# A change to a kernel

A Trainium2 kernel in raw Bass. Each change is traced through the code before it is run; then its result is given, and at the end why.

## The inputs

From the reference program:

~~~python
D_MODEL = 1024
BATCH = 1
SEQ = 256
DEPTH = 1
D_FF = 2816
A_HEADS = 8
A_HEAD_DIM = 64
A_WIDTH = A_HEADS * A_HEAD_DIM
MOBA_BLOCK = 256
MOBA_TOPK = 3
Q_CHUNK = 64
G_GROUPS = 8
G_CHUNK = 128
G_WIDTH = 512
G_GROUP_DIM = G_WIDTH // G_GROUPS
IN_WIDTH = 3 * A_WIDTH + 2 * G_WIDTH
N_BRANCHES = 2
EPS = 1e-6
N_META = 16
NORM_EPS = 1e-6
HG_HEADS = 8
HG_DK = D_MODEL // HG_HEADS
HG_DV = D_MODEL // HG_HEADS
HG_WIDTH = HG_HEADS * HG_DK
HG_CHUNK = 16
MLA_HEADS = 8
QK_NOPE = 128
QK_ROPE = 64
V_HEAD = 128
Q_LORA = 256
KV_LORA = 256
ROPE_THETA = 10000.0
ATTN_BLOCK = 128
FFN_HIDDEN = ((8 * D_MODEL + 3 * 256 - 1) // (3 * 256)) * 256
IN_SIZES = (HG_WIDTH, HG_WIDTH, HG_WIDTH, HG_WIDTH,
            Q_LORA, KV_LORA, QK_ROPE,
            D_MODEL, D_MODEL)
IN_COLS = sum(IN_SIZES)
_drawn_inputs = setup_inputs
def setup_inputs(seed=0):
    out = dict(first_inputs(seed))
    for name, value in second_inputs(seed + 1).items():
        if name != "x":
            out[name + "_2"] = value
    return out
def setup_inputs(seed=0):
    import zlib
    import numpy as np
    out = dict(_drawn_inputs(seed))
    spreads = {}
    factors = {'gmlp_ln_g': 6.617,
     'gmlp_ln_b': 8.0,
     'b_gate': 8.0,
     'b_gate_2': 8.0,
     'lb_logits_2': 16.969,
     'hg_norm_g_2': 26.184,
     'q_a_norm_g_2': 8.0,
     'kv_a_norm_g_2': 8.0,
     'mix_post_g_2': 3.463,
     'ffn_pre_g_2': 3.474,
     'ffn_post_g_2': 16.215}
    for name, (base, spread) in spreads.items():
        noise = np.random.default_rng([zlib.crc32(name.encode()), seed]).standard_normal(out[name].shape)
        drawn = base * np.exp(spread * noise) if base else spread * noise
        out[name] = __import__('jax').numpy.asarray(drawn.astype(out[name].dtype))
    for name, factor in factors.items():
        out[name] = (out[name] * factor).astype(out[name].dtype)
    return out
~~~

## The kernel

This version passes the check below. Parts that the changes do not touch are left out, as marked.

~~~python
from contextlib import ExitStack
import numpy as np
import concourse.bass as bass
from concourse import mybir
F32 = mybir.dt.float32
F32R = mybir.dt.float32r
ALU = mybir.AluOpType
ACT = mybir.ActivationFunctionType
AX_X = mybir.AxisListType.X
P = 128
D = 1024
DC = D // P
SEQ = 256
META = 16
L2 = SEQ + META
X_ROW = 320
WARM_UP = 8
X0 = META
FF = 2816
PAIRS = FF // 256
# ... lines 21 to 24 left out
GG, GC, GW = 8, 128, 512
# ... lines 26 to 28 left out
QL = 256
MLA_SCALE = float(NOPE + ROPE) ** -0.5
LEVELS = [0, 1, 2, 4, 8, 16, 32, 64]
RING = 3
SLAB = 2048
FFN_SLABS = 3 * PAIRS
N_FFN = [0, FFN_SLABS + 26, 2 * FFN_SLABS + 26 + 43]
# ... lines 36 to 42 left out
VEC = {}
_at = 0
for _name, _k in VEC_ROWS:
    VEC[_name] = _at
    _at += _k
NVEC = _at
# ... lines 49 to 65 left out
    return tab
SEMS = """
slab_used hi_ready lo_ready slab0_in hi0_ready lo0_ready hi1_ready lo1_ready
# ... lines 69 to 75 stand in the diff
SEMS1 = """
gelu_done gsig_done s1_mm s1_masked s1_biased exp1_done p1_ready p1_T p1_copied pv1_mm attn_hi attn_lo
ln_stats vln_ready mixed_mm gm_ready gm_hi gm_lo merged1 merged1b half_done m_hi m_lo
# ... lines 79 to 86 left out
def program(nc, a, vec_d, id_d, tab_d, out):
    ctx = ExitStack()
    with ctx:
# ... lines 90 to 95 left out
        ps = ctx.enter_context(nc.psum_tensor("ps", [P, 8, 512], F32))
        stage = sb("stage", [P, RING, SLAB], F32)
        w_hi = sb("w_hi", [P, RING, SLAB], F32R)
        w_lo = sb("w_lo", [P, RING, SLAB], F32R)
        small = sb("small", [P, 96], F32)
        x_hi = sb("x_hi", [P, DC, X_ROW], F32R)[:, :, 0:L2]
        x_lo = sb("x_lo", [P, DC, X_ROW], F32R)[:, :, 0:L2]
# ... lines 103 to 106 left out
        sq = sb("sq", [P, DC, SEQ], F32)
        ar = sb("ar", [P, 17408], F32)
        tab = sb("tab", [P, TAB], F32)
        ident = sb("ident", [P, P], F32)
        vec = sb("vec", [P, NVEC], F32)
        gfp = sb("gfp", [P, DC], F32)
        lb = sb("lb", [P, 6, DC], F32)
        ones = sb("ones", [P, P], F32)
        eps = sb("eps", [P, 1], F32)
        pick = sb("pick", [P, 63], F32)
        ss = sb("ss", [P, 2, L2], F32)
# ... lines 118 to 122 left out
        def view(at, *dims):
            n = int(np.prod(dims))
            v = ar[:, at:at + n]
            if len(dims) == 1:
                return v
            names = "abcd"[:len(dims)]
            return v.rearrange("p (" + " ".join(names) + ") -> p " + " ".join(names),
                               **dict(zip(names, dims)))
# ... lines 131 to 141 stand in the diff
        def pair(v):
            return v.rearrange("p (c t) -> p c t", c=2)
        qT, kT = view(2048, 4, SEQ), view(3072, 4, SEQ)
        V1 = view(4096, NT, AW)
        uT = view(5120, 4, SEQ)
# ... lines 147 to 150 left out
        wsT = view(15360, GG, GC)
# ... lines 152 to 155 left out
        meta = sb("meta", [P, 2, DC, META], F32)
# ... lines 157 to 205 left out
        def up(n, it, per=6):
# ... lines 207 to 210 left out
        def mixer1_act(act, split_hi, input_hi):
# ... lines 212 to 224 left out
            def attn_hi(g):
                act.wait_ge(s["pv1_mm"], g + 1)
                nc.scalar.activation(a_hi[:, 2 * g:2 * g + 2, :].rearrange("p c t -> p (c t)"), ps[:, 4, :],
                                     ACT.Copy).then_inc(s["attn_hi"], 1)
            for i in range(26):
                if i == 21:
                    for half in range(2):
                        act.wait_ge(s["merged1b"], half + 1)
                        nc.scalar.activation(x_hi[:, 4 + 2 * half:6 + 2 * half, X0:], pair(tC[:, 512 * half:512 * half + 512]),
                                             ACT.Copy).then_inc(s["m_hi"], 1)
                if i == 25:
                    input_hi(a_hi, vec[:, VEC["ffn2_norm"]:], 8, [3])
                split_hi(n + i + 3)
                if i == 19:
                    act.wait_ge(s["merged1"], 1)
                    nc.scalar.activation(x_hi[:, 0:4, X0:], tA.rearrange("p (c t) -> p c t", c=4), ACT.Copy).then_inc(s["m_hi"], 1)
# ... lines 241 to 246 stand in the diff
                if i == 9:
                    attn_hi(0)
                if i == 10:
# ... lines 250 to 262 left out
                if i == 15:
                    act.wait_ge(s["gm_ready"], 1)
                    nc.scalar.activation(a_hi[:, 4:8, :], tA.rearrange("p (c t) -> p c t", c=4), ACT.Copy).then_inc(s["gm_hi"], 1)
                if i == 17:
                    for c in range(16):
                        act.wait_ge(s["evac"], 10 + c // 2 + 1)
                        nc.scalar.activation(gates[:, c, :], gates[:, c, :], ACT.Sigmoid,
                                             bias=vec[:, VEC["b_gate"] + c:VEC["b_gate"] + c + 1]).then_inc(s["gsig_done"], 1)
        def mixer1_dve(dve, split_lo, seq, input_lo, residual, inverse):
            n = N_MIX1
            bc2 = rstd[:, 0, X0:].unsqueeze(1).to_broadcast([P, 2, SEQ])
# ... lines 274 to 279 stand in the diff
                    dve.wait_ge(s["p1_T"], 4)
                m0 = mask[:, L2 - P:].unsqueeze(1).to_broadcast([P, 2, P])
                m1 = mask[:, L2 - SEQ:].unsqueeze(1).to_broadcast([P, 4, SEQ])
                for b in range(2):
                    nc.vector.scalar_tensor_tensor(out=S1[:, 2 * b:2 * b + 2, 0:P],
                                                   in0=ps[:, 6 + b, 0:SEQ].rearrange("p (h k) -> p h k", h=2),
                                                   scalar=AD ** -0.5, in1=m0, op0=ALU.mult, op1=ALU.add).then_inc(s["s1_masked"], 1)
                nc.vector.scalar_tensor_tensor(out=S1[:, :, P:], in0=ps[:, 4:6, :].rearrange("p b (h k) -> p (b h) k", h=2),
                                               scalar=AD ** -0.5, in1=m1, op0=ALU.mult, op1=ALU.add).then_inc(s["s1_masked"], 1)
# ... lines 289 to 299 left out
            def attn_lo(g):
                dve.wait_ge(s["attn_hi"], g + 1)
                nc.vector.tensor_tensor(a_lo[:, 2 * g:2 * g + 2, :].rearrange("p c t -> p (c t)"), ps[:, 4, :],
                                        a_hi[:, 2 * g:2 * g + 2, :].rearrange("p c t -> p (c t)").bitcast(F32),
                                        ALU.subtract).then_inc(s["attn_lo"], 1)
# ... lines 305 to 310 left out
            def layer_norm_apply():
                dve.wait_ge(s["std_ready"], 4)
                nc.vector.reciprocal(small[:, 60:62], small[:, 58:60]).then_inc(s["rstd_ready"], 1)
# ... lines 314 to 334 left out
            for i in range(26):
# ... lines 336 to 338 left out
                    nc.vector.tensor_tensor(dst, acc(i), bc2, ALU.mult).then_inc(s["evac"], 1)
# ... lines 340 to 345 left out
                elif i < 8:
                    nc.vector.tensor_tensor(uT[:, 2 * (i - 6):2 * (i - 5), :], acc(i), bc2, ALU.mult).then_inc(s["evac"], 1)
                elif i < 18:
                    nc.vector.tensor_tensor(gates[:, 2 * (i - 10):2 * (i - 9), :], acc(i), bc2, ALU.mult).then_inc(s["evac"], 1)
                elif i < 22:
# ... lines 351 to 355 left out
                        nc.vector.tensor_tensor((tA, tB, tC)[i - 18], y, gt, ALU.mult).then_inc(s["evac"], 1)
                    if i == 20:
                        merged_lo(0, 0, 4)
                    if i == 21:
                        dve.wait_ge(s["evac"], 21)
                        for half in range(2):
# ... lines 362 to 368 left out
                            nc.vector.tensor_tensor(tC[:, v], tC[:, v], tD[:, v], ALU.add).then_inc(s["merged1b"], 1)
# ... lines 370 to 372 left out
                else:
# ... lines 374 to 376 left out
                    dve.wait_ge(s["h_new"], 8 + i - 22 + 1)
                    input_lo(i - 22, vec[:, VEC["ffn2_norm"]:], 16, (a_hi, a_lo))
                if i == 6:
                    group_probs(0)
                if i == 21:
# ... lines 382 to 387 stand in the diff
                    attn_lo(0)
                if i == 10:
# ... lines 390 to 396 left out
                if i == 15:
                    spatial_gate()
                    dve.wait_ge(s["gm_hi"], 1)
                    nc.vector.tensor_tensor(a_lo[:, 4:8, :], tA.rearrange("p (c t) -> p c t", c=4),
                                            a_hi[:, 4:8, :].bitcast(F32), ALU.subtract).then_inc(s["gm_lo"], 1)
        def mixer2_act(act, split_hi, load_table):
# ... lines 403 to 409 left out
            for i in range(43):
                if i < 2:
                    src, sqs, dst, g = ((cq, cq_sq, a_hi[:, 0:2, :], "q_a_norm_g_2"), (ckv, ckv_sq, kv_part(a_hi), "kv_a_norm_g_2"))[i]
                    act.wait_ge(s["evac"], E2 + i + 1)
                    nc.scalar.activation(sqs, src, ACT.Square).then_inc(s["csq_done"], 1)
                    for c in range(2):
                        k = VEC[g] + c
                        nc.scalar.activation(dst[:, c, :], src[:, c, :], ACT.Copy, scale=vec[:, k:k + 1]).then_inc(s["ac_hi"], 1)
                if 35 <= i < 39:
                    j = i - 35
                    act.wait_ge(s["merged2"], j + 1)
                    nc.scalar.activation(x_hi[:, 2 * j:2 * j + 2, X0:], pair(mT[:, j % 2, :]), ACT.Copy).then_inc(s["m2_hi"], 1)
                if i >= 39:
# ... lines 423 to 427 left out
                    for c in range(2):
                        k = VEC["mix_post_g_2"] + 2 * j + c
                        nc.scalar.activation(mg[:, 2 * j + c, :], mixer_out(j)[:, c, :], ACT.Copy,
                                             scale=vec[:, k:k + 1]).then_inc(s["mg_done"], 1)
# ... lines 432 to 604 left out
                            nc.vector.tensor_tensor(dst, acc(j, w), bc(R2[:, L2 - w:], 2), ALU.mult).then_inc(s["evac"], 1)
# ... lines 606 to 616 left out
                    nc.vector.tensor_tensor(k_pe, ps[:, 7, 0:L2], R2, ALU.mult).then_inc(s["evac"], 1)
                elif i in (3, 4, 9, 10):
                    j = i - 3 if i < 5 else i - 7
                    nc.vector.tensor_tensor(q2[:, 2 * j:2 * j + 2, :], acc(i, SEQ), bc(R2[:, X0:], 2), ALU.mult).then_inc(s["evac"], 1)
# ... lines 621 to 625 left out
                    nc.vector.tensor_tensor(q_pe[:, 2 * j:2 * j + 2, :], pair(ps[:, 12 - i, :]), bc(r_q, 2), ALU.mult).then_inc(s["evac"], 1)
# ... lines 627 to 638 left out
                    nc.vector.tensor_tensor(kn[:, 4 * j:4 * j + 2, :], ps[:, k:k + 2, 0:L2], bc(r_kv, 2), ALU.mult).then_inc(s["evac"], 1)
                elif 11 <= i < 15:
                    j = i - 11
                    nc.vector.tensor_tensor(f2[:, 2 * j:2 * j + 2, :], acc(i, L2), bc(R2, 2), ALU.mult).then_inc(s["evac"], 1)
                elif 15 <= i < 19:
                    j = i - 15
                    nc.vector.tensor_tensor(gB[:, 2 * j:2 * j + 2, :], acc(i, SEQ), bc(R2[:, X0:], 2), ALU.mult).then_inc(s["evac"], 1)
                elif 19 <= i < 23:
                    j = i - 19
                    nc.vector.tensor_tensor(hiT[:, 2 * j:2 * j + 2, :], acc(i, L2), bc(R2, 2), ALU.mult).then_inc(s["evac"], 1)
# ... lines 649 to 651 left out
                    nc.vector.tensor_tensor(yb[:, 2 * j:2 * j + 2, :], acc(i, SEQ), gB[:, 2 * j:2 * j + 2, :], ALU.mult).then_inc(s["evac"], 1)
# ... lines 653 to 656 left out
                    nc.vector.tensor_tensor(hgs[:, 2 * j:2 * j + 2, :], acc(i, SEQ), bc(R2[:, X0:], 2), ALU.mult).then_inc(s["evac"], 1)
                elif 31 <= i < 35:
                    j = i - 31
                    nc.vector.tensor_tensor(gA[:, 2 * j:2 * j + 2, :], acc(i, SEQ), bc(R2[:, X0:], 2), ALU.mult).then_inc(s["evac"], 1)
# ... lines 661 to 666 left out
                    nc.vector.tensor_tensor(m, acc(i, SEQ), gA[:, 2 * j:2 * j + 2, :], ALU.mult).then_inc(s["evac"], 1)
# ... lines 668 to 732 left out
                nc.vector.tensor_tensor(hb, hb, v, ALU.add).then_inc(s["h_new"], 1)
# ... lines 734 to 739 left out
        def _(sp):
# ... lines 741 to 793 left out
            q0, f0, i0, g0, cq0, ckv0, kpe0 = 0, 1024, 2048, 3072, 4096, 4096 + QL, 4096 + 2 * QL
# ... lines 795 to 819 left out
        def _(pool):
            chain = [0]
            def seq(ins):
                chain[0] += 1
                ins.then_inc(s["pool_chain"], 1)
                pool.wait_ge(s["pool_chain"], chain[0])
            def sum_squares(dst, src, done, base, chunks=DC):
                pool.wait_ge(s[done], base + 1)
                seq(nc.gpsimd.tensor_tensor(dst, src[:, 0, :], src[:, 1, :], ALU.add))
                for c in range(2, chunks):
                    if c % 2 == 0:
                        pool.wait_ge(s[done], base + c // 2 + 1)
                    last = nc.gpsimd.tensor_tensor(dst, dst, src[:, c, :], ALU.add)
                    if c < chunks - 1:
                        seq(last)
                last.then_inc(s["ss_ready"], 1)
            ssx = ss[:, 0, X0:]
# ... lines 837 to 839 left out
            nc.gpsimd.memset(ones[:], 1.0 / D).then_inc(s["ones_ready"], 1)
            sum_squares(ssx, sq, "sq_done", 0, DC - 2)
            pool.wait_ge(s["ws_loaded"], 16)
# ... lines 843 to 856 stand in the diff
            nc.gpsimd.tensor_tensor(vg, vg, ln_b.unsqueeze(1).to_broadcast([P, NT, GW]), ALU.add).then_inc(s["vln_ready"], 1)
            pool.wait_ge(s["evac"], 20)
            nc.gpsimd.tensor_tensor(tA, tA, tB, ALU.add).then_inc(s["merged1"], 1)
            pool.wait_ge(s["mean_done"], 2)
            sum_squares(ssx, sq, "sq_done", 8)
            pool.wait_ge(s["mean_done"], 3)
# ... lines 863 to 867 left out
            for part, (v, sw, cos, sin) in enumerate(((k_pe, k_sw, tab[:, T_COS:T_COS + L2], tab[:, T_SIN:T_SIN + L2]),
# ... lines 869 to 878 left out
                nc.gpsimd.tensor_tensor(v, v, sw, ALU.add).then_inc(s["rope_done"], 1)
                pool.wait_ge(s["rope_done"], part + 1)
            pool.wait_ge(s["rstd_ready"], 7)
            pool.wait_ge(s["xlo_done"], 32)
# ... lines 883 to 896 left out
        def _(act):
# ... lines 898 to 903 left out
            def split_hi(n, it=None):
# ... lines 905 to 909 left out
                if it is None and n in (N_MIX2 + 5, N_MIX2 + 6):
# ... lines 911 to 913 left out
                    last.then_inc(s["hi_ready"], 1)
# ... lines 915 to 920 left out
                nc.scalar.activation(o, i, ACT.Copy).then_inc(s["hi_ready"], 1)
            def squares(b):
                nc.scalar.activation(sq[:, 2 * b:2 * b + 2, :], h[:, 2 * b:2 * b + 2, :], ACT.Square).then_inc(s["sq_done"], 1)
            def input_hi(dst, g, base, bs=range(4), late=False):
                for b in bs:
                    act.wait_ge(s["h_new"], base + b + 1)
                    for c in (2 * b, 2 * b + 1):
                        nc.scalar.activation(dst[:, c, :], h[:, c, :], ACT.Copy, scale=g[:, c:c + 1]).then_inc(s["xhi_done"], 1)
                    if not late:
                        squares(b)
            def root(mean, src, dst=std[:, 0, X0:], loaded=False):
                if not loaded:
                    load_table(ACT.Sqrt)
                act.wait_ge(s["mean_done"], mean)
                nc.scalar.activation(dst, src, ACT.Sqrt, bias=eps[:]).then_inc(s["std_ready"], 1)
            def ffn(f, lookahead=True):
                n, J0 = N_FFN[f], PAIRS * f
                def gate(J, m, it=None):
                    if J == J0:
                        split_hi(m + 3, it)
                    act.wait_ge(s["gate_scaled"], up(J + 1, it, 2))
                    nc.scalar.activation(ga_a, ga_s, ACT.Silu).then_inc(s["silu_done"], 1)
                    if J > J0:
                        split_hi(m + 3, it)
                def hidden(J, m, it=None, pf=True):
                    act.wait_ge(s["hidden"], up(J + 1, it, 2))
                    if not (f == 0 and J < 2 and it is None):
                        act.wait_ge(s["slab_used"], up(m - 1, it))
                    nc.scalar.activation(hidden_part(f, 0, J), pair(hid), ACT.Copy).then_inc(s["hid_hi_done"], 1)
                    if pf:
# ... lines 951 to 960 stand in the diff
                        gate(J0 + 1 + b, n + 2 + 3 * b, it)
                        hidden(J0 + 1 + b, n + 3 + 3 * b, it)
                        split_hi(n + 4 + 3 * b + 3, it)
                if not lookahead:
                    last = n + FFN_SLABS - 1
                    for j in (PAIRS - 2, PAIRS - 1):
                        m = n + 3 * j - 1
                        gate(J0 + j, m)
                        hidden(J0 + j, m + 1, pf=m + 4 <= last)
                        if m + 5 <= last:
                            split_hi(m + 5)
# ... lines 972 to 994 stand in the diff
            split_hi(N_MIX1 + 2)
            root(2, ps[:, 4, 0:SEQ])
            root(2, token_means(), rcol[:, 0, 0:2], loaded=True)
            mixer1_act(act, split_hi, input_hi)
# ... lines 999 to 1016 left out
            for c in range(2):
                act.wait_ge(s[("h_first", "h_new")[c]], (1, 17)[c])
                nc.scalar.activation(a_hi[:, c, :], h[:, c, :], ACT.Copy, scale=g[:, c:c + 1]).then_inc(s["xhi_done"], 1)
# ... lines 1020 to 1029 left out
            for b in range(4):
# ... lines 1031 to 1035 left out
                nc.scalar.activation(sq[:, 2 * b:2 * b + 2, :].rearrange("p c t -> p (c t)"), ps[:, 4 + b, :],
                                     ACT.Square).then_inc(s["ysq_done"], 1)
                for c in range(2):
                    nc.scalar.activation(yg[:, 2 * b + c, :], ps[:, 4 + b, SEQ * c:SEQ * c + SEQ], ACT.Copy,
                                         scale=pg[:, 2 * b + c:2 * b + c + 1]).then_inc(s["yg_done"], 1)
            root(7, token_means(), rcol[:, 0, 0:2], loaded=True)
        @block.vector
        def _(dve):
            chain = [0]
            def seq(ins):
                chain[0] += 1
                ins.then_inc(s["dve_chain"], 1)
                dve.wait_ge(s["dve_chain"], chain[0])
            def split_lo(n, it=None):
                if it is None and n >= N_ALL:
                    return
                dve.wait_ge(s["hi_ready"], up(n + 1, it))
                if it is None and n in (N_MIX2 + 5, N_MIX2 + 6):
                    for los, his, src in zip(q_parts(w_lo, n), q_parts(w_hi, n), q_parts(stage, n)):
                        for o, b, i in zip(los, his, src):
                            last = nc.vector.tensor_tensor(o, i, b.bitcast(F32), ALU.subtract)
                    last.then_inc(s["lo_ready"], 1)
                    return
                if it is None and n == N_MIX2 + 2:
                    o, b = (v[:, n % RING, 0:D].rearrange("p (k two c) -> p k two c", k=DC, two=2) for v in (w_lo, w_hi))
                    i = wview(stage, n, DC, ROPE).unsqueeze(2).to_broadcast([P, DC, 2, ROPE])
                else:
                    o, b, i = (v[:, n % RING, 0:slab_words(n)] for v in (w_lo, w_hi, stage))
                nc.vector.tensor_tensor(o, i, b.bitcast(F32), ALU.subtract).then_inc(s["lo_ready"], 1)
            def input_lo(b, g, base, dst=(x_hi[:, :, X0:], x_lo[:, :, X0:]), chunks=(0, 1)):
                for c in (2 * b + j for j in chunks):
                    dve.wait_ge(s["xhi_done"], base + c + 1)
                    nc.vector.scalar_tensor_tensor(out=dst[1][:, c, :], in0=h[:, c, :], scalar=g[:, c:c + 1],
                                                   in1=dst[0][:, c, :].bitcast(F32), op0=ALU.mult,
                                                   op1=ALU.subtract).then_inc(s["xlo_done"], 1)
            def inverse(k, dst=rstd[:, 0, X0:], src=std[:, 0, X0:]):
                dve.wait_ge(s["std_ready"], k)
                nc.vector.reciprocal(dst, src).then_inc(s["rstd_ready"], 1)
# ... lines 1074 to 1086 stand in the diff
                    nc.vector.tensor_tensor(pair(up_s), ps[:, 6:8, 0:SEQ] if first else pair(ps[:, 2 + J % 2, :]), bc2,
                                            ALU.mult).then_inc(s["up_scaled"], 1)
                    dve.wait_ge(s["up_scaled"], up(J + 1, it, 2))
                    dve.wait_ge(s["silu_done"], up(J + 1, it, 2))
                    nc.vector.tensor_tensor(hid, ga_a, up_s, ALU.mult).then_inc(s["hidden"], 1)
                    dve.wait_ge(s["hidden"], up(J + 1, it, 2))
                    dve.wait_ge(s["hid_hi_done"], up(J + 1, it, 2))
                    nc.vector.tensor_tensor(hidden_part(f, 1, J), pair(hid), hidden_part(f, 0, J).bitcast(F32),
                                            ALU.subtract).then_inc(s["hid_lo_done"], 1)
                    if pf:
                        split_lo(m + 3, it)
                inverse(rstd_count)
                dve.wait_ge(s["rstd_ready"], rstd_count)
                gate(J0, n, first=True)
                hidden(J0, n + 1, first=f > 0)
                loops = (PAIRS - 1) // 2 if lookahead else (PAIRS - 3) // 2
                with dve.Fori(0, loops) as it:
                    for b in range(2):
                        gate(J0 + 1 + b, n + 2 + 3 * b, it)
                        hidden(J0 + 1 + b, n + 3 + 3 * b, it)
                        split_lo(n + 4 + 3 * b + 3, it)
# ... lines 1108 to 1115 left out
            def residual(b, scale, y=None):
                hb = h[:, 2 * b:2 * b + 2, :]
                nc.vector.scalar_tensor_tensor(out=hb, in0=pair(ps[:, 4 + b, :]) if y is None else y, scalar=scale, in1=hb,
                                               op0=ALU.mult, op1=ALU.add).then_inc(s["h_new"], 1)
# ... lines 1120 to 1131 left out
            def ffn_residual(f, g, base, after=None):
                n = N_FFN[f]
                for b in range(4):
                    if b < 3:
                        dve.wait_ge(s["y_bank"], 3 * f + b + 1)
                    else:
                        dve.wait_ge(s["slab_used"], n + FFN_SLABS)
                    residual(b, 0.5)
                    if after is not None and b:
# ... lines 1141 to 1193 stand in the diff
            seq(nc.vector.tensor_tensor(lb[:, 1, :], l0, lb[:, 0, :], ALU.subtract))
# ... lines 1195 to 1201 stand in the diff
            mixer1_dve(dve, split_lo, seq, input_lo, residual, inverse)
            ffn(1, 5)
            ffn_residual(1, gfp, 24, add_squares2)
# ... lines 1205 to 1210 left out
            for i in range(NT):
                for b in range(2):
                    dve.wait_ge(s["yg_T"], 1)
                    o = out_tok[:, i, 512 * b:512 * b + 512]
                    nc.vector.scalar_tensor_tensor(out=o, in0=ps[:, 2 * i + b, :], scalar=rcol[:, 1, i:i + 1], in1=o,
                                                   op0=ALU.mult, op1=ALU.add).then_inc(s["out_copied"], 1)
        @block.tensor
        def _(pe):
# ... lines 1219 to 1222 left out
            def slab_ready(n, it=None):
                pe.wait_ge(s["lo_ready"], up(n + 1, it))
            def feature_slab(n, outs, src=(x_hi[:, :, X0:], x_lo[:, :, X0:]), it=None, parts_base=None, parts="xlo_done", counts=range(1, DC + 1)):
                if n == 0:
                    pe.wait_ge(s["lo0_ready"], 1)
                else:
                    slab_ready(n, it)
# ... lines 1230 to 1236 stand in the diff
                            last = products(outs[c], wh[:, k, P * c:P * c + P], wl[:, k, P * c:P * c + P],
                                            src[0][:, k, :], src[1][:, k, :], k == 0, k == DC - 1, skip=True)
                    last.then_inc(s["slab_used"], 1)
# ... lines 1240 to 1245 left out
            def second_slab(outs, src, mean):
                wh, wl = wview(w_hi, 1, DC), wview(w_lo, 1, DC)
                for c in range(2):
                    if c == 0:
                        pe.wait_ge(s["lo1_ready"], 1)
                    else:
                        slab_ready(1)
                    for k in range(DC):
                        if c == 1 and k == 2:
                            mean()
                        last = products(outs[c], wh[:, k, P * c:P * c + P], wl[:, k, P * c:P * c + P],
                                        src[0][:, k, :], src[1][:, k, :], k == 0, k == DC - 1)
                last.then_inc(s["slab_used"], 1)
            def first_slabs(n, outs, srcs, base, mean):
                def part(j, ks):
                    slab_ready(n + j)
                    wh, wl = wview(w_hi, n + j, DC), wview(w_lo, n + j, DC)
                    for k in ks:
                        pe.wait_ge(s["xlo_done"], base + k + 1)
# ... lines 1265 to 1268 left out
                for k in range(0, DC - 2, 2):
                    part(0, (k, k + 1))
                    part(1, (k, k + 1))
# ... lines 1272 to 1278 stand in the diff
                hh, hl = hidden_part(f, 0, J), hidden_part(f, 1, J)
                order = [(k, m) for m in range(DC) for k in range(2)] if last_one else [(k, m) for k in range(2) for m in range(DC)]
# ... lines 1281 to 1287 stand in the diff
            def halves(bank):
                return [ps[:, bank, 0:SEQ], ps[:, bank, SEQ:2 * SEQ]]
            def mean_mm(k, o, width=SEQ):
                pe.wait_ge(s["ss_ready"], k)
                return nc.tensor.matmul(o, ones[:], ss[:, 0, X0:], start=True, stop=True)
            def turn(src, done):
                for i in range(NT):
# ... lines 1295 to 1309 stand in the diff
                pe.wait_ge(s[squares_done], 4)
                nc.tensor.matmul(o, ones[:], sq[:, DC - 2, :], start=False, stop=False)
                nc.tensor.matmul(o, ones[:], sq[:, DC - 1, :], start=False, stop=True).then_inc(s["mean_done"], 1)
            def token_sums(k, squares_done):
                pe.wait_ge(s["ss_ready"], k)
                pe.wait_ge(s[squares_done], 4)
                for i in range(NT):
                    for j, v in enumerate((ss[:, 0, X0:], sq[:, DC - 2, :], sq[:, DC - 1, :])):
                        last = nc.tensor.matmul(ps[:, 4, SEQ + 2 * i:SEQ + 2 * i + 2], v[:, P * i:P * i + P], ones[:, 0:2],
                                                start=j == 0, stop=j == 2)
                last.then_inc(s["mean_done"], 1)
# ... lines 1321 to 1350 stand in the diff
                down_slab(f, n + FFN_SLABS - 1, J0 + PAIRS - 1, last_one=True)
            def token_slab(n, outs):
                slab_ready(n)
                wh, wl = wview(w_hi, n, DC), wview(w_lo, n, DC)
# ... lines 1355 to 1369 left out
            def mixer1():
                n = N_MIX1
                def scores(g):
                    pe.wait_ge(s["evac"], 4)
                    for c2 in range(2):
# ... lines 1375 to 1379 left out
                        for half in range(2):
                            r = AD * half
# ... lines 1382 to 1387 stand in the diff
                        for j in range(3):
                            last = nc.tensor.transpose(ps[:, 4 + o, P * j:P * j + P], S1[:, o, P * j:P * j + P], ident[:])
# ... lines 1390 to 1408 left out
                def mean():
# ... lines 1410 to 1413 left out
                    last.then_inc(s["mean_done"], 1)
                x = (x_hi[:, :, X0:], x_lo[:, :, X0:])
                first_slabs(n, [[ps[:, b, 0:SEQ] for b in (0, 1)], [ps[:, b, 0:SEQ] for b in (2, 3)]], [x, x], 8, mean)
                for i in range(2, 26):
# ... lines 1418 to 1420 left out
                    outs = [ps[:, k, 0:SEQ], ps[:, k + 1, 0:SEQ]]
# ... lines 1422 to 1429 left out
                            pe.wait_ge(s["gm_lo"], 1)
                        branch_slab(n + i, 4 * (i % 2), k)
# ... lines 1432 to 1439 stand in the diff
                    if i == 9:
                        attend(0)
# ... lines 1442 to 1593 left out
                    nc.tensor.matmul(ps[:, 5, 0:L2], ones[:], ss[:, 1, :], start=True, stop=True).then_inc(s["mean_done"], 1)
# ... lines 1595 to 1731 left out
~~~

## The check

Each version is built for the chip and then run in the instruction-level simulator with its race detector on. The run must end, and the outputs must be finite and agree with the reference within bounds. A version can fail by a data race, a semaphore race, a deadlock, NaN or inf, wrong values, a read of memory that it has not written, or a refusal by the build. The simulator fills memory that was never written with NaN and refuses most reads of bytes that still belong to an earlier tile.

## Change 1, to the kernel above

~~~diff
--- before.py
+++ after.py
@@ -69,7 +69,7 @@
 x_loaded0 x_loaded1 vec_loaded id_loaded tab_loaded ws_loaded gm_loaded meta_loaded store_done
 vec_T x_T meta_T ws_T vec_ready ones_ready gfp_ready ws_masked ws_T_copied lb_exp lb_ready meta_T_copied meta_hi meta_lo
 h_new xhi_done xlo_done sq_done ss_ready mean_done std_ready rstd_ready
-y_bank y_zeroed gate_scaled silu_done up_scaled hidden hid_hi_done hid_lo_done evac
+y_bank gate_scaled silu_done up_scaled hidden hid_hi_done hid_lo_done evac
 hT_T hT_copied yg_done ysq_done yg_T out_copied
 dve_chain dve_chain2 pool_chain
 """.split()
@@ -131,11 +131,13 @@
         x_tok = view(0, NT, D)
         vrows = view(2048, P)
         ws = view(14336, GG, GC)
-        meta_tok = view(2304, D)
+        meta_tok = view(7168, D)
         ga_s, ga_a = view(0, 512), view(512, 512)
         up_s, hid = view(1024, 512), view(1536, 512)
         def ffn_input(f):
             return (x_hi[:, :, X0:], x_lo[:, :, X0:]) if f == 0 else (a_hi[:], a_lo[:])
+        def first_rows(c):
+            return ps[:, 4 + c // 2, SEQ * (c % 2):SEQ * (c % 2) + SEQ]
         def hidden_part(f, part, J):
             c = 2 * (J % 2)
             return (a_hi, a_lo)[part][:, c:c + 2, :] if f == 0 else (x_hi, x_lo)[part][:, 4 + c:6 + c, X0:]
@@ -241,6 +243,8 @@
                 if 22 <= i < 25:
                     input_hi(a_hi, vec[:, VEC["ffn2_norm"]:], 8, [i - 22])
                 if i == 5:
+                    act.wait_ge(s["lb_ready"], 1)
+                    nc.scalar.activation(lb[:, 1:3, :], lb[:, 1:3, :], ACT.Exp).then_inc(s["lb_exp"], 1)
                     exps(0)
                 if i == 8:
                     copy_probs(0)
@@ -274,6 +278,26 @@
             def acc(i):
                 k = 6 if i == 2 else 2 * (i % 2)
                 return ps[:, k:k + 2, 0:SEQ]
+            def forget_bounds():
+                dve.wait_ge(s["lb_exp"], 1)
+                seq(nc.vector.tensor_tensor(lb[:, 3, :], lb[:, 1, :], lb[:, 2, :], ALU.add))
+                seq(nc.vector.reciprocal(lb[:, 3, :], lb[:, 3, :]))
+                seq(nc.vector.tensor_tensor(lb[:, 4, :], lb[:, 1, :], lb[:, 3, :], ALU.mult))
+                seq(nc.vector.tensor_scalar(lb[:, 5, :], lb[:, 4, :], -1.0, 1.0, ALU.mult, ALU.add))
+            def spatial_weights_and_meta():
+                dve.wait_ge(s["ws_T"], 1)
+                nc.vector.tensor_copy(wsT.rearrange("p g i -> p (g i)"), ps[:, 6:8, :].rearrange("p b i -> p (b i)")).then_inc(s["ws_T_copied"], 1)
+                dve.wait_ge(s["meta_T"], 1)
+                gp = vec[:, VEC["mix_pre_g_2"]:VEC["mix_pre_g_2"] + DC].unsqueeze(2).to_broadcast([P, DC, META])
+                nc.vector.tensor_copy(meta[:, 0], ps[:, 5, 0:P].rearrange("p (c t) -> p c t", c=DC)).then_inc(s["meta_T_copied"], 1)
+                dve.wait_ge(s["meta_T_copied"], 1)
+                seq(nc.vector.tensor_tensor(meta[:, 1], meta[:, 0], meta[:, 0], ALU.mult))
+                nc.vector.tensor_reduce(ss[:, 1, 0:META], meta[:, 1].rearrange("p c t -> p t c"), AX_X, ALU.add)
+                seq(nc.vector.tensor_tensor(meta[:, 0], meta[:, 0], gp, ALU.mult))
+                nc.vector.tensor_copy(x_hi[:, :, 0:META], meta[:, 0]).then_inc(s["meta_hi"], 1)
+                dve.wait_ge(s["meta_hi"], 1)
+                nc.vector.tensor_tensor(x_lo[:, :, 0:META], meta[:, 0], x_hi[:, :, 0:META].bitcast(F32),
+                                        ALU.subtract).then_inc(s["meta_lo"], 1)
             def group_scores(g):
                 dve.wait_ge(s["s1_mm"], g + 1)
                 if g:
@@ -382,6 +406,10 @@
                     split_lo(n + i + 2)
                 if i < 22 and i != 20 or i == 25:
                     split_lo(n + i + 3)
+                if i == 3:
+                    spatial_weights_and_meta()
+                if i == 7:
+                    forget_bounds()
                 if i == 5:
                     group_scores(0)
                 if i == 9:
@@ -843,14 +871,14 @@
             nc.gpsimd.affine_select(out=ws, in_=ws, compare_op=ALU.is_ge, fill=0.0, base=0,
                                     pattern=[[0, GG], [-1, GC]], channel_multiplier=1).then_inc(s["ws_masked"], 1)
             nc.gpsimd.dma_start(tab[:], tab_d).then_inc(s["tab_loaded"], 16)
+            pool.wait_ge(s["mean_done"], 1)
+            sum_squares(ssx, sq, "sq_done", 4)
             pool.wait_ge(s["ws_T"], 1)
             nc.gpsimd.dma_start(ln_g, a["gmlp_ln_g"].partition_broadcast(P)).then_inc(s["gm_loaded"], 16)
             nc.gpsimd.dma_start(ln_b, a["gmlp_ln_b"].partition_broadcast(P)).then_inc(s["gm_loaded"], 16)
             for half in range(2):
                 src = a["gmlp_b_s"].rearrange("l (c two) i -> l two c i", two=2)[:, half]
                 nc.gpsimd.dma_start(gbias[64 * half:64 * half + 64], src.partition_broadcast(64)).then_inc(s["gm_loaded"], 16)
-            pool.wait_ge(s["mean_done"], 1)
-            sum_squares(ssx, sq, "sq_done", 4)
             pool.wait_ge(s["vln_ready"], 2)
             pool.wait_ge(s["gm_loaded"], 64)
             seq(nc.gpsimd.tensor_tensor(vg, vg, ln_g.unsqueeze(1).to_broadcast([P, NT, GW]), ALU.mult))
@@ -951,10 +979,6 @@
                         split_hi(m + 3, it)
                 gate(J0, n)
                 hidden(J0, n + 1)
-                act.wait_ge(s["meta_T_copied"], 1)
-                act.wait_ge(s["up_scaled"], J0 + 1)
-                nc.scalar.activation(ps[:, 4:8, :].rearrange("p b c -> p (b c)"), ones[:, 0:1].to_broadcast([P, 4 * 512]),
-                                     ACT.Copy, scale=0.0).then_inc(s["y_zeroed"], 1)
                 loops = (PAIRS - 1) // 2 if lookahead else (PAIRS - 3) // 2
                 with act.Fori(0, loops) as it:
                     for b in range(2):
@@ -972,23 +996,27 @@
             act.wait_ge(s["ones_ready"], 1)
             load_table(ACT.Square)
             act.wait_ge(s["vec_ready"], 1)
+            g = vec[:, VEC["ffn1_norm"]:]
             for b in range(4):
+                act.wait_ge(s["x_T"], b + 1)
+                for c in (2 * b, 2 * b + 1):
+                    nc.scalar.activation(x_hi[:, c, X0:], first_rows(c), ACT.Copy, scale=g[:, c:c + 1]).then_inc(s["xhi_done"], 1)
                 if b in (0, 2):
                     act.wait_ge(s["slab0_in"] if b == 0 else slab_in[0], 16)
-                    w = slice(SLAB // 4 * b, SLAB // 4 * b + SLAB // 2)
-                    nc.scalar.activation(w_hi[:, 0, w], stage[:, 0, w], ACT.Copy).then_inc(s["hi0_ready" if b == 0 else "hi_ready"], 1)
-                input_hi(ffn_input(0)[0], vec[:, VEC["ffn1_norm"]:], 0, [b], late=b > 1)
+                w = slice(SLAB // 4 * b, SLAB // 4 * b + SLAB // 4)
+                nc.scalar.activation(w_hi[:, 0, w], stage[:, 0, w], ACT.Copy).then_inc(s["hi0_ready" if b < 3 else "hi_ready"], 1)
             wait_slab(act, 1, None)
             for c in range(2):
                 nc.scalar.activation(wview(w_hi, 1, DC)[:, :, P * c:P * c + P], wview(stage, 1, DC)[:, :, P * c:P * c + P],
                                      ACT.Copy).then_inc(s["hi_ready" if c else "hi1_ready"], 1)
-            squares(2)
-            squares(3)
+                if c == 0:
+                    for b in range(2):
+                        nc.scalar.activation(sq[:, 2 * b:2 * b + 2, :], pair(ps[:, 4 + b, :]), ACT.Square).then_inc(s["sq_done"], 1)
+            for b in range(2, 4):
+                nc.scalar.activation(sq[:, 2 * b:2 * b + 2, :], pair(ps[:, 4 + b, :]), ACT.Square).then_inc(s["sq_done"], 1)
             load_table(ACT.Sqrt)
             split_hi(2)
-            root(1, ps[:, 3, 0:SEQ], loaded=True)
-            act.wait_ge(s["lb_ready"], 1)
-            nc.scalar.activation(lb[:, 1:3, :], lb[:, 1:3, :], ACT.Exp).then_inc(s["lb_exp"], 1)
+            root(1, ps[:, 1, 0:SEQ], loaded=True)
             load_table(ACT.Silu)
             ffn(0)
             input_hi(x_hi[:, :, X0:], vec[:, VEC["mix_norm"]:], 4)
@@ -1074,13 +1102,11 @@
             bc2 = rstd[:, 0, X0:].unsqueeze(1).to_broadcast([P, 2, SEQ])
             def ffn(f, rstd_count, lookahead=True):
                 n, J0 = N_FFN[f], PAIRS * f
-                g0 = 0 if f == 0 else 4
+                first_gate = ps[:, 0:4:3, 0:SEQ] if f == 0 else ps[:, 4:6, 0:SEQ]
                 def gate(J, m, it=None, first=False):
                     dve.wait_ge(s["slab_used"], up(m + 1, it))
-                    nc.vector.tensor_tensor(pair(ga_s), ps[:, g0:g0 + 2, 0:SEQ] if first else pair(ps[:, J % 2, :]), bc2,
+                    nc.vector.tensor_tensor(pair(ga_s), first_gate if first else pair(ps[:, J % 2, :]), bc2,
                                             ALU.mult).then_inc(s["gate_scaled"], 1)
-                    if f == 0 and first:
-                        spatial_weights_and_meta()
                     split_lo(m + 3, it)
                 def hidden(J, m, it=None, pf=True, first=False):
                     dve.wait_ge(s["slab_used"], up(m + 1, it))
@@ -1141,53 +1167,30 @@
                         after(b - 1)
                     dve.wait_ge(s["h_new"], base // 2 + b + 1)
                     input_lo(b, g, base)
-            def spatial_weights_and_meta():
-                dve.wait_ge(s["lb_exp"], 1)
-                seq(nc.vector.tensor_tensor(lb[:, 3, :], lb[:, 1, :], lb[:, 2, :], ALU.add))
-                seq(nc.vector.reciprocal(lb[:, 3, :], lb[:, 3, :]))
-                seq(nc.vector.tensor_tensor(lb[:, 4, :], lb[:, 1, :], lb[:, 3, :], ALU.mult))
-                seq(nc.vector.tensor_scalar(lb[:, 5, :], lb[:, 4, :], -1.0, 1.0, ALU.mult, ALU.add))
-                dve.wait_ge(s["ws_T"], 1)
-                nc.vector.tensor_copy(wsT.rearrange("p g i -> p (g i)"), ps[:, 4:6, :].rearrange("p b i -> p (b i)")).then_inc(s["ws_T_copied"], 1)
-                dve.wait_ge(s["meta_T"], 1)
-                gp = vec[:, VEC["mix_pre_g_2"]:VEC["mix_pre_g_2"] + DC].unsqueeze(2).to_broadcast([P, DC, META])
-                nc.vector.tensor_copy(meta[:, 0], ps[:, 6, 0:P].rearrange("p (c t) -> p c t", c=DC)).then_inc(s["meta_T_copied"], 1)
-                dve.wait_ge(s["meta_T_copied"], 1)
-                seq(nc.vector.tensor_tensor(meta[:, 1], meta[:, 0], meta[:, 0], ALU.mult))
-                nc.vector.tensor_reduce(ss[:, 1, 0:META], meta[:, 1].rearrange("p c t -> p t c"), AX_X, ALU.add)
-                seq(nc.vector.tensor_tensor(meta[:, 0], meta[:, 0], gp, ALU.mult))
-                nc.vector.tensor_copy(x_hi[:, :, 0:META], meta[:, 0]).then_inc(s["meta_hi"], 1)
-                dve.wait_ge(s["meta_hi"], 1)
-                nc.vector.tensor_tensor(x_lo[:, :, 0:META], meta[:, 0], x_hi[:, :, 0:META].bitcast(F32),
-                                        ALU.subtract).then_inc(s["meta_lo"], 1)
             dve.wait_ge(s["vec_T"], 1)
             nc.vector.tensor_copy(vec[:], ps[:, 0, 0:NVEC]).then_inc(s["vec_ready"], 1)
             dve.wait_ge(s["vec_ready"], 1)
             def tokens_in(b):
                 dve.wait_ge(s["x_T"], b + 1)
                 nc.vector.tensor_copy(h[:, 2 * b:2 * b + 2, :].rearrange("p c t -> p (c t)"), ps[:, 4 + b, :]).then_inc(s["h_new"], 1)
-            def first_split_lo(b):
-                dve.wait_ge(s["hi0_ready" if b == 0 else "hi_ready"], 1)
-                w = slice(SLAB // 2 * b, SLAB // 2 * b + SLAB // 2)
+            g = vec[:, VEC["ffn1_norm"]:]
+            for b in range(4):
+                for c in (2 * b, 2 * b + 1):
+                    dve.wait_ge(s["xhi_done"], c + 1)
+                    nc.vector.scalar_tensor_tensor(out=x_lo[:, c, X0:], in0=first_rows(c), scalar=g[:, c:c + 1],
+                                                   in1=x_hi[:, c, X0:].bitcast(F32), op0=ALU.mult,
+                                                   op1=ALU.subtract).then_inc(s["xlo_done"], 1)
+                dve.wait_ge(s["hi0_ready" if b < 3 else "hi_ready"], b + 1 if b < 3 else 1)
+                w = slice(SLAB // 4 * b, SLAB // 4 * b + SLAB // 4)
                 nc.vector.tensor_tensor(w_lo[:, 0, w], stage[:, 0, w], w_hi[:, 0, w].bitcast(F32),
-                                        ALU.subtract).then_inc(s["lo0_ready" if b == 0 else "lo_ready"], 1)
-            g = vec[:, VEC["ffn1_norm"]:]
-            tokens_in(0)
-            first_split_lo(0)
-            tokens_in(1)
-            dve.wait_ge(s["h_new"], 2)
-            input_lo(0, g, 0)
-            tokens_in(2)
-            input_lo(1, g, 0)
-            tokens_in(3)
-            first_split_lo(1)
-            dve.wait_ge(s["h_new"], 4)
-            input_lo(2, g, 0)
-            input_lo(3, g, 0)
+                                        ALU.subtract).then_inc(s["lo0_ready" if b < 3 else "lo_ready"], 1)
             for c in range(2):
                 dve.wait_ge(s["hi_ready" if c else "hi1_ready"], 1 + c)
                 o, b, i = (wview(v, 1, DC)[:, :, P * c:P * c + P] for v in (w_lo, w_hi, stage))
                 nc.vector.tensor_tensor(o, i, b.bitcast(F32), ALU.subtract).then_inc(s["lo_ready" if c else "lo1_ready"], 1)
+            for b in range(4):
+                tokens_in(b)
+            split_lo(2)
             l0 = vec[:, VEC["lb_logits_2"]:VEC["lb_logits_2"] + DC]
             l1 = vec[:, VEC["lb_logits_2"] + DC:VEC["lb_logits_2"] + 2 * DC]
             seq(nc.vector.tensor_tensor(lb[:, 0, :], l0, l1, ALU.max))
@@ -1195,7 +1198,6 @@
             nc.vector.tensor_tensor(lb[:, 2, :], l1, lb[:, 0, :], ALU.subtract).then_inc(s["lb_ready"], 1)
             nc.vector.tensor_tensor(gfp[:], vec[:, VEC["final_norm"]:VEC["final_norm"] + DC],
                                     vec[:, VEC["mix_pre_g_2"]:VEC["mix_pre_g_2"] + DC], ALU.mult).then_inc(s["gfp_ready"], 1)
-            split_lo(2)
             ffn(0, 1)
             ffn_residual(0, vec[:, VEC["mix_norm"]:], 8)
             split_lo(N_MIX1 + 2)
@@ -1230,7 +1232,9 @@
                 wh, wl = wview(w_hi, n, DC), wview(w_lo, n, DC)
                 if parts_base is not None:
                     for k in range(DC):
-                        if n == 0 and k == 4:
+                        if n == 0 and k in (2, 4):
+                            pe.wait_ge(s["lo0_ready"], k // 2 + 1)
+                        if n == 0 and k == 6:
                             slab_ready(n)
                         pe.wait_ge(s[parts], parts_base + counts[k])
                         for c in range(2):
@@ -1272,7 +1276,7 @@
                 part(0, (DC - 2, DC - 1)).then_inc(s["slab_used"], 1)
                 mean()
                 part(1, (DC - 2, DC - 1)).then_inc(s["slab_used"], 1)
-            def down_slab(f, n, J, last_one=False, it=None):
+            def down_slab(f, n, J, last_one=False, it=None, first=False):
                 slab_ready(n, it)
                 pe.wait_ge(s["hid_lo_done"], up(J + 1, it, 2))
                 wh, wl = wview(w_hi, n, 2), wview(w_lo, n, 2)
@@ -1281,7 +1285,7 @@
                 for k, m in order:
                     o = ps[:, 4 + m // 2, SEQ * (m % 2):SEQ * (m % 2) + SEQ]
                     last = products(o, wh[:, k, P * m:P * m + P], wl[:, k, P * m:P * m + P], hh[:, k, :], hl[:, k, :],
-                                    False, last_one and k == 1, skip=True)
+                                    first and k == 0 and m % 2 == 0, last_one and k == 1, skip=True)
                     if last_one and k == 1 and m in (1, 3, 5):
                         last.then_inc(s["y_bank"], 1)
                 last.then_inc(s["slab_used"], 1)
@@ -1295,15 +1299,6 @@
                     for c in range(DC):
                         last = nc.tensor.transpose(ps[:, 2 * i + c // 4, P * (c % 4):P * (c % 4) + P], src[:, c, P * i:P * i + P], ident[:])
                     last.then_inc(s[done], 1)
-            def spatial_weights_and_meta():
-                pe.wait_ge(s["ws_masked"], 1)
-                for g in range(GG):
-                    last = nc.tensor.transpose(ps[:, 4 + g // 4, P * (g % 4):P * (g % 4) + P], ws[:, g, :], ident[:])
-                last.then_inc(s["ws_T"], 1)
-                pe.wait_ge(s["meta_loaded"], 16)
-                for c in range(DC):
-                    last = nc.tensor.transpose(ps[:, 6, META * c:META * c + META], meta_tok[0:META, P * c:P * c + P], ident[0:META, 0:META])
-                last.then_inc(s["meta_T"], 1)
             def late_mean(k, squares_done, o):
                 pe.wait_ge(s["ss_ready"], k)
                 nc.tensor.matmul(o, ones[:], ss[:, 0, X0:], start=True, stop=False)
@@ -1321,30 +1316,36 @@
             def ffn(f, base, norm, rec):
                 n, J0 = N_FFN[f], PAIRS * f
                 def gate(J, m, it=None, first=False):
-                    if J >= 1:
+                    if J > 1:
                         pe.wait_ge(s["gate_scaled"], up(max(J - 1, 1), it, 2))
-                    outs = [ps[:, 0, 0:SEQ], ps[:, 1, 0:SEQ]] if first else halves(J % 2)
+                    outs = [ps[:, 0, 0:SEQ], ps[:, 3, 0:SEQ]] if first else halves(J % 2)
                     feature_slab(m, outs, ffn_input(f), it=it, parts_base=base if first else None)
                 def upward(J, m, it=None):
-                    if J >= 1:
+                    if J == 1:
+                        pe.wait_ge(s["gate_scaled"], 1)
+                    else:
                         pe.wait_ge(s["up_scaled"], up(max(J - 1, 1), it, 2))
                     feature_slab(m, halves(2 + J % 2), ffn_input(f), it=it)
                 if f == 0:
                     gate(J0, n, first=True)
-                    second_slab(halves(2), ffn_input(f), lambda: late_mean(norm, "sq_done", ps[:, 3, 0:SEQ]))
-                    spatial_weights_and_meta()
+                    second_slab(halves(2), ffn_input(f), lambda: late_mean(norm, "sq_done", ps[:, 1, 0:SEQ]))
                     pe.wait_ge(s["std_ready"], rec)
-                    pe.wait_ge(s["gate_scaled"], J0 + 1)
                 else:
                     first_slabs(n, [[ps[:, 4 + 2 * j, 0:SEQ], ps[:, 5 + 2 * j, 0:SEQ]] for j in range(2)], [ffn_input(f)] * 2, base,
                                 lambda: mean_mm(norm, ps[:, 2 + J0 % 2, 0:SEQ]).then_inc(s["mean_done"], 1))
-                with pe.Fori(0, (PAIRS - 1) // 2) as it:
+                if f == 0:
+                    pe.wait_ge(s["h_new"], 4)
+                for b in range(2):
+                    J = J0 + 1 + b
+                    gate(J, n + 2 + 3 * b)
+                    upward(J, n + 3 + 3 * b)
+                    down_slab(f, n + 4 + 3 * b, J - 1, first=b == 0)
+                with pe.Fori(0, (PAIRS - 3) // 2) as it:
                     for b in range(2):
-                        J = J0 + 1 + b
-                        gate(J, n + 2 + 3 * b, it)
-                        upward(J, n + 3 + 3 * b, it)
-                        pe.wait_ge(s["y_zeroed"], f + 1)
-                        down_slab(f, n + 4 + 3 * b, J - 1, it=it)
+                        J = J0 + 3 + b
+                        gate(J, n + 8 + 3 * b, it)
+                        upward(J, n + 9 + 3 * b, it)
+                        down_slab(f, n + 10 + 3 * b, J - 1, it=it)
                 if f == 2:
                     pe.wait_ge(s["hid_lo_done"], 3 * PAIRS)
                     turn(h, "hT_T")
@@ -1382,6 +1383,16 @@
                             last = nc.tensor.matmul(ps[:, 4 + half, SEQ * c2:SEQ * c2 + SEQ], qT[r:r + AD, c, P:],
                                                     kT[r:r + AD, c, :], start=True, stop=True)
                     last.then_inc(s["s1_mm"], 1)
+                def spatial_weights_and_meta():
+                    pe.wait_ge(s["evac"], 3)
+                    pe.wait_ge(s["ws_masked"], 1)
+                    for g in range(GG):
+                        last = nc.tensor.transpose(ps[:, 6 + g // 4, P * (g % 4):P * (g % 4) + P], ws[:, g, :], ident[:])
+                    last.then_inc(s["ws_T"], 1)
+                    pe.wait_ge(s["meta_loaded"], 16)
+                    for c in range(DC):
+                        last = nc.tensor.transpose(ps[:, 5, META * c:META * c + META], meta_tok[0:META, P * c:P * c + P], ident[0:META, 0:META])
+                    last.then_inc(s["meta_T"], 1)
                 def turn_probs(g):
                     pe.wait_ge(s["p1_ready"], 2 * g + 2)
                     for o in range(4):
@@ -1432,8 +1443,12 @@
                     else:
                         o = mixer_out(i - 22)
                         feature_slab(n + i, [o[:, 0, :], o[:, 1, :]], parts_base=0 if i == 22 else None, parts="m_lo", counts=(1, 1, 1, 1, 2, 2, 3, 3))
+                    if i == 3:
+                        spatial_weights_and_meta()
                     if i == 4:
                         pe.wait_ge(s["std_ready"], 3)
+                        pe.wait_ge(s["ws_T_copied"], 1)
+                        pe.wait_ge(s["meta_T_copied"], 1)
                         scores(0)
                     if i == 8:
                         turn_probs(0)
~~~

### Trace

1. The hunks in order.
 - SEMS drops `y_zeroed`.
 - `meta_tok` moves from `ar` words 2304.. to 7168..8191; `first_rows(c)` names PSUM banks 4-7.
 - mixer1_act gains the `lb` Exp at i == 5; mixer1_dve gains `forget_bounds` (i == 7) and `spatial_weights_and_meta` (i == 3, banks 6, 7 and 5).
 - Pool moves `sum_squares(ssx, sq, "sq_done", 4)` ahead of its wait on `ws_T`.
 - ACT ffn loses the zeroing write of banks 4-7. The ACT prologue reads x from PSUM, splits slab 0 in quarters, and takes its root from bank 1.
 - DVE ffn's first gate reads banks 0 and 3. Its prologue writes `x_lo` from PSUM, then runs `tokens_in`, then `split_lo(2)`.
 - PE: quarter waits in `feature_slab`, `first` in `down_slab`, the first gate on banks 0 and 3, the mean in bank 1, two peeled trips, and the transposes moved into mixer1.

2. Slab 0 quarters. ACT increments `hi0_ready` for b = 0, 1, 2 and `hi_ready` for b = 3. DVE waits `hi0_ready` 1, 2, 3, then `hi_ready` 1, and increments `lo0_ready` three times and `lo_ready` once. PE waits `lo0_ready` 1 at the start, 2 at k = 2, 3 at k = 4, and `slab_ready(0)`, which is `lo_ready` 1, at k = 6. A quarter is 512 words; with DC = 8 and 256 columns per k, that is two k values. Stage halves: b = 0 waits `slab0_in`, b = 2 waits `slab_in[0]`; quarters 1 and 3 lie in the same halves. Slab 1: `hi1_ready` 1, then `hi_ready` 2 and `lo_ready` 2. All counts agree.

3. x parts. ACT waits `x_T` b + 1 and increments `xhi_done` per c to 8. DVE waits c + 1, reads `first_rows(c)` and writes `x_lo`, so `xlo_done` reaches 8. PE waits `parts_base + counts[k]`. Could ACT and DVE collide in one bank? ACT writes chunk c + 1 from bank 4 + b while DVE reads chunk c of the same bank. No semaphore separates ACT's read of chunk 1 (bank 4) from DVE's read of chunk 0 (bank 4), since DVE waits only `xhi_done` >= 1. The Trainium skill's PSUM page says that ScalarE read with VectorE read of one bank and quadrant raises a collision, even at disjoint columns. Whether the simulator's detector counts two reads is the question. The unchanged code has similar pairs to compare: `attn_hi(g)` on ACT reads `ps[:, 4, :]` and `attn_lo` waits for it in full. In the final section ACT's loop reads `ps[:, 4 + b, :]` for Square and for the `yg` copies; the waits there are left out. The check names a race as an access pair that nothing orders; two reads of unchanged bytes give no different values in a detector of that kind. This remains a risk, not a certainty.

4. Further reads of banks 4-7. ACT's squares read banks 4-7 after `hi1_ready`; DVE's `tokens_in` reads them too. The next writer is PE's first `down_slab`. DVE's reads end at `h_new` 4, and PE waits `h_new` 4. ACT's squares end at `sq_done` 4, which `late_mean` waits for on PE. ACT's `x_hi` reads precede `xhi_done` 8, behind `xlo_done` 8. All readers are ordered before the write.

5. Bank 1 and bank 3. First gate outputs: bank 0 and bank 3, columns 0:256. `second_slab(halves(2))` uses bank 2 in halves. DVE's first up read was `ps[:, 6:8]` only for `first`; f = 0 passes `first=f > 0`, so it reads bank 2. The mean goes to bank 1, and ACT's root reads bank 1. Who touches bank 1 next? Gate J = 1 writes `halves(1)`, bank 1. PE waits `std_ready` rec before it, which covers ACT's root. Banks 0 and 3 next: gate J = 1 has no `gate_scaled` wait under `J > 1`, and bank 1 needs none. Upward J = 1 writes `halves(3)`, bank 3, and waits `gate_scaled` 1, which closes DVE's read. `ps[:, 0:4:3, 0:SEQ]` selects banks 0 and 3, a legal free step. `vec` was read from bank 0 at `vec_ready`; ACT's `x_hi` waits it, and so `xlo_done` covers PE.

6. Peeled trips for f = 1, J0 = 11. Gate J = 12 waits `gate_scaled` 11 (J - 1 in the count; max(11, 1) = 11), meaning pair J index 10 done. The first gate for f = 1 uses banks 4 and 5, and up banks 6 and 7; gate J = 12 uses bank 0, last used by gate J = 10, the eleventh. That closes. Upward J = 12 uses bank 2, last read by J = 10. Then `down_slab` 12 - 1 = 11 writes banks 4-7 with start: DVE's reads of 4-7 precede `hid_lo_done` 12, which the down slab waits. ACT's mean read in bank `2 + J0 % 2` = 3: upward J = 13 writes bank 3 after `up_scaled` 12, which follows `inverse`. Closed.

7. Loops. PE: two peeled plus (11 - 3)/2 = 4 trips of two gives J0 + 1 .. J0 + 10, ten. ACT and DVE keep five trips, or four and two unrolled pairs with `lookahead=False`. `up(n, it, per)` has its body partly left out, with default 6 per trip and 2 per J, so base J0 + 3 and n + 8 match: trip 0 gate n + 8, the last trip n + 8 + 3 + 18 = n + 29, its down n + 31; the final is n + 32. Slab ring slots use n % 3; a trip is 6 slabs, and n + 8 keeps its slot. hidden_part parity repeats every two J. In the loop `J > 1` holds for J0 + 3.

8. Accumulation. `down_slab` first: start for k == 0 and even m. By the Trainium skill's PSUM page, `first_mm` clears the bits of the whole bank, then m odd finds the bits clear and overwrites. Order for `last_one=False` is k outer, so k = 0 runs m = 0..7: m = 0 starts bank 4, m = 1 lands on clear bits. `products` makes several matmuls; its body is left out, but it takes the start flag as in `feature_slab`. For m = 1 start False, its first matmul overwrites and later ones add. The bits of banks 4-7 left by x transposes are cleared by start. Both peeled downs use `first=b == 0`, so only once per f. For f = 2 the same.

9. Mixer1 moves. Transposes on PE at i == 3 end: wait `evac` 3, then write banks 6, 7, 5. acc(2) uses banks 6 and 7, evacuated at `evac` 3; i = 3 uses banks 2 and 3. Bank 5's previous readers: ffn residual from banks 4-7, and `mean()` in mixer1's `first_slabs` writes `ps[:, 4, 0:SEQ]`, with token means in bank 4. `first_slabs` waits `xlo_done`, hence `h_new`, for the residuals. i = 4 then waits `ws_T_copied` and `meta_T_copied` before `scores(0)` writes banks 4, 5. Banks 6, 7 are next used by later parts after these waits. PE at i = 4 runs its slab into 0, 1 first. DVE at i == 3 waits `ws_T` after evac(3): PE at i = 3 needs `lo_ready` for n + 3 only, and DVE's `split_lo(n + i + 3)` precedes it. No cycle.

10. Buffers. `ws` at 14336..15359; `wsT` 15360..16383; `meta_tok` 7168..8191. ffn uses 0..2047. mixer1 writes by i = 3: qT 2048, kT 3072; V1 4096 and uT 5120..6143 come later; words 7168.. belong to left-out views, such as `gates`. `gates` is written from i == 10 on, and exps(0) at i = 5. DVE's `meta_T` wait at i == 3 precedes everything DVE writes later, and the transpose precedes what PE allows by `scores`. The SP load of meta occurs at the start; `x_tok` is 0..2047, `vrows` 2048... `hgs`-type views come later. `ln_g`, `ln_b`, `gbias` are DMAs after `ws_T`. ws_T used to gate `ln_g` and `ln_b` because they overlay `ws`, still kept; if the three overlay `meta_tok`, `ws_T` would not cover the meta transposes, but the view lines are left out.

11. Pool. `sum_squares(…, 4)` needs `mean_done` 1 and `sq_done` 5..8 from the squares after ffn 0, now before the `ws_T` wait, which comes at mixer1 i = 3. The old order would deadlock, since `ws_T` needs mixer1's mean; the new one does not. `gm_loaded` 64 follows before `vg`. `spatial_gate` at i = 15 is later.

12. lb. ACT at i == 5 waits `lb_ready` (early) and increments `lb_exp`; DVE at i == 7 waits it. Exp table: `exps(0)` follows at once; the body of `exps` is left out. DVE `lb` is needed only in mixer2. `seq` is passed in as an argument. ACT at i = 5 waits in `exps` for `group_scores`, DVE i = 5, which precedes i = 7.

13. `meta_hi` and `meta_lo` write `x_hi[:, :, 0:META]` and `x_lo[:, :, 0:META]`, disjoint columns from X0, consumed in mixer2. `ss[:, 1, 0:META]` is likewise later. `wsT` copy at i = 3 writes 15360.., read at i about 15. `split_lo(2)` on DVE now precedes lb work; ACT's `split_hi(2)` waits only its stage. `h` is first written by `tokens_in`, and read in ffn_residual by DVE after.

14. Weighing: no certain failure is found. The riskiest new access is the overlapping ACT and DVE read of banks 4-7 in the prologue, where nothing orders the reads; both are reads. The first `down_slab` start over banks 4-7 is closed by `pe.wait_ge(s["h_new"], 4)` and `sq_done` 4. The left-out overlay at 7168 is the second risk. The forecast is a pass, with a data race as the alternative.

Verdict before the run: it passes the check (chance of passing: 70 in 100).

### Result

The version failed with a data race.

~~~text
PsumBankConflict: PSUM bank conflict (core 0): DVE READ(ps) and the earlier Activation READ(ps) both use PSUM bank 4, partitions 0-31, and nothing orders them: the earlier instruction is Activation instruction #5 and engine DVE is only synchronized with Activation instructions through #4.
Prior Instruction I-581 : ACT Activation out=[dt.float32r@x_hi_set+336:[[2560, 128], [1, 256]]] in=[dt.float32@ps_set+2304:[[4096, 128], [1, 256]], 0, dt.float32@vec_set+1:[[117, 128], [1, 1]], 0] func=ActivationFunctionType.Copy  update:S[xhi_done]++1
Current Instruction I-1467 : DVE TensorScalarPtr wait:S[xhi_done]>=1 out=[dt.float32r@x_lo_set+16:[[2560, 128], [1, 256]]] in=[dt.float32@ps_set+2048:[[4096, 128], [1, 256]], dt.float32@vec_set:[[117, 128], [1, 1]], dt.float32@x_hi_set+16:[[2560, 128], [1, 256]]] op0=AluOpType.mult reverse0=False op1=AluOpType.subtract reverse1=False apply_transpose=False is_tensor_scalar_addr=False is_scalar_tensor_tensor=True is_tensor_tensor_scan=False negate_second_output=False  update:S[xlo_done]++1
~~~

## Trying a fix

Step 3 found this pair: Activation instruction #5 reads chunk 1 of bank 4 while DVE, past `xhi_done` >= 1, reads chunk 0. Each bank needs its readers taken in turn, including the squares and `tokens_in` reads of step 4, on banks 4 to 7.

~~~diff
--- before.py
+++ after.py
@@ -1012,6 +1012,8 @@
                 if c == 0:
                     for b in range(2):
+                        act.wait_ge(s["xlo_done"], 2 * b + 2)
                         nc.scalar.activation(sq[:, 2 * b:2 * b + 2, :], pair(ps[:, 4 + b, :]), ACT.Square).then_inc(s["sq_done"], 1)
             for b in range(2, 4):
+                act.wait_ge(s["xlo_done"], 2 * b + 2)
                 nc.scalar.activation(sq[:, 2 * b:2 * b + 2, :], pair(ps[:, 4 + b, :]), ACT.Square).then_inc(s["sq_done"], 1)
             load_table(ACT.Sqrt)
@@ -1173,9 +1175,10 @@
             def tokens_in(b):
                 dve.wait_ge(s["x_T"], b + 1)
+                dve.wait_ge(s["sq_done"], b + 1)
                 nc.vector.tensor_copy(h[:, 2 * b:2 * b + 2, :].rearrange("p c t -> p (c t)"), ps[:, 4 + b, :]).then_inc(s["h_new"], 1)
             g = vec[:, VEC["ffn1_norm"]:]
             for b in range(4):
                 for c in (2 * b, 2 * b + 1):
-                    dve.wait_ge(s["xhi_done"], c + 1)
+                    dve.wait_ge(s["xhi_done"], 2 * b + 2)
                     nc.vector.scalar_tensor_tensor(out=x_lo[:, c, X0:], in0=first_rows(c), scalar=g[:, c:c + 1],
                                                    in1=x_hi[:, c, X0:].bitcast(F32), op0=ALU.mult,
~~~

Each bank now passes from ACT's `x_hi` reads to DVE's `x_lo` reads, then to ACT's square, then to `tokens_in`. Every wait looks back at work that the other engine issues earlier, so no cycle arises, and the counts end at 8, 8 and 4. The risk is a second fault that this one hid: the strided read of banks 0 and 3, or a left-out view over `meta_tok`. A pass is more likely than not. Chance of passing: 77 in 100.

The patched version passed the check.

The pass bears out that the unordered ACT and DVE reads of banks 4-7, of which the message names the first, were the fault; neither the overlay at 7168 nor the strided read stops the run. The patch cures it; no chip ran it. DVE gives up its overlap with ACT's copy of each bank's second chunk. The `sq_done` waits for banks 4 and 5 add nothing, since `hi_ready` 2 already covers those squares. The waits around the squares were not run alone.

## Why change 1 failed

The rule comes from the message and from the Trainium skill's PSUM page: a ScalarE read and a VectorE read of one bank and quadrant collide, even at disjoint columns, and colliding reads mostly return wrong data. A chip would be harmed when the two reads overlap in time.

Before the change, `tokens_in` was the one reader of banks 4-7 in the prologue; `input_hi` and `input_lo` read `h` in SBUF.

The trace in hindsight. Step 3 found the exact pair and cited the deciding rule, then set it aside: "two reads of unchanged bytes give no different values in a detector of that kind". That was assumed. The page it cited says that colliding reads raise an error and mostly return wrong data, and the check counts a PSUM bank conflict as a race. `dve.wait_ge(s["xhi_done"], c + 1)` against an ACT loop over both chunks of one bank settled it on paper. The same step took `attn_lo` for comparison, yet that code waits for `attn_hi` in full before its read of the bank, which argues for ordering.

Step 4 checked the readers of banks 4-7 only against PE's next write. It listed ACT's squares and DVE's `tokens_in` without testing them against each other: `tokens_in` waits `x_T`, not `sq_done`, and DVE's earlier wait for `hi_ready` 2 covers only the squares of banks 4 and 5. Nor did it test the squares against DVE's `x_lo` reads, for which ACT waited on nothing.

Step 6 has a slip without consequence: it takes J = 10 for the last use of banks 0 and 2 before pair 12, but mixer1 runs in between and its slabs use banks 0-3. DVE reads those results before the `input_lo` writes that `first_slabs` of ffn 1 waits for, so the writes are still ordered.

Step 14 then ranked an unordered pair as a mere risk.

To carry over. When a change lets two engines access the same 32-partition quadrant of one PSUM bank, require an order between every such pair of accesses, reads against reads included, whichever columns they touch. A semaphore counted per half-bank chunk releases the second engine too early if the first engine still has accesses to that bank to make.
